# Batched cross-partition sum, bias add and row store for the second set of modulation vectors (g1, sh2, sc2, g2)

A Trainium2 kernel in Tile, reviewed for correctness before it was run.

## The reference

~~~python
import math
import jax
import jax.numpy as jnp
from jax import lax
import numpy as np
D_MODEL = 1024
BATCH = 1
SEQ = 512
DEPTH = 1
N_MOD = 6
EPS = 1e-6
GM_CHUNK = 128
GM_HEAD = 128
GM_GROUPS = D_MODEL // GM_HEAD
GM_WIDTH = GM_GROUPS * GM_HEAD
SSM_INNER = 2 * D_MODEL
SSM_HEAD_DIM = 64
SSM_HEADS = SSM_INNER // SSM_HEAD_DIM
SSM_GROUPS = 8
SSM_STATE = 128
SSM_CONV = 4
SSM_CHUNK = 128
CONV_DIM = SSM_INNER + 2 * SSM_GROUPS * SSM_STATE
D_FF = 4 * D_MODEL
IN_SIZES = (GM_WIDTH, GM_WIDTH, SSM_INNER, CONV_DIM, SSM_HEADS, D_MODEL, D_MODEL)
IN_WIDTH = sum(IN_SIZES)
kernel_name = 'hybrid_sgu_ssd_block'
def _split_offsets(sizes):
    offs, acc = [], 0
    for s in sizes[:-1]:
        acc += s
        offs.append(acc)
    return offs
def rms_norm(x, w=None):
    xf = x.astype(jnp.float32)
    y = xf * lax.rsqrt(jnp.mean(jnp.square(xf), axis=-1, keepdims=True) + EPS)
    if w is not None:
        y = y * w.astype(jnp.float32)
    return y.astype(x.dtype)
def gated_group_rms_norm(y, z, w, groups):
    g = y.astype(jnp.float32) * jax.nn.silu(z.astype(jnp.float32))
    gs = g.reshape(*g.shape[:-1], groups, -1)
    gs = gs * lax.rsqrt(jnp.mean(jnp.square(gs), axis=-1, keepdims=True) + EPS)
    return (gs.reshape(g.shape) * w.astype(jnp.float32)).astype(y.dtype)
def sgu_branch(u, v, norm_w, ws, bs):
    b, s, _ = v.shape
    u = jax.nn.gelu(u)
    v = rms_norm(jax.nn.gelu(v), norm_w)
    vc = v.reshape(b, s // GM_CHUNK, GM_CHUNK, GM_GROUPS, GM_HEAD)
    causal = jnp.tril(jnp.ones((GM_CHUNK, GM_CHUNK), dtype=bool))
    ws_c = jnp.where(causal[None], ws, jnp.zeros_like(ws))
    sv = jnp.einsum('gij,bnjgd->bnigd', ws_c, vc) + bs.T[None, None, :, :, None]
    return u * sv.reshape(b, s, GM_WIDTH)
def ssd_scan(xs, dt, A, Bm, Cm):
    b, s, h, p = xs.shape
    g, n = Bm.shape[-2], Bm.shape[-1]
    hpg = h // g
    q = SSM_CHUNK
    nc = s // q
    def to_chunks(t):
        return jnp.swapaxes(t.reshape(b, nc, q, *t.shape[2:]), 0, 1)
    xdt = (xs.astype(jnp.float32) * dt[..., None]).reshape(b, s, g, hpg, p)
    a = (dt * A).reshape(b, s, g, hpg)
    causal = jnp.tril(jnp.ones((q, q), dtype=bool))
    def step(state, inp):
        x_c, a_c, B_c, C_c = inp
        cum = jnp.cumsum(a_c, axis=1)
        cum_t = jnp.moveaxis(cum, 1, -1)
        seg = cum_t[..., :, None] - cum_t[..., None, :]
        decay = jnp.exp(jnp.where(causal, seg, -jnp.inf))
        cb = jnp.einsum('bign,bjgn->bgij', C_c, B_c)
        y_intra = jnp.einsum('bgij,bghij,bjghp->bighp', cb, decay, x_c)
        y_inter = jnp.einsum('bign,bghpn->bighp', C_c, state) * jnp.exp(cum)[..., None]
        last = cum[:, -1]
        w_end = jnp.exp(last[:, None] - cum)
        new_state = state * jnp.exp(last)[..., None, None] + jnp.einsum(
            'bjgn,bjgh,bjghp->bghpn', B_c, w_end, x_c)
        return new_state, y_intra + y_inter
    state0 = jnp.zeros((b, g, hpg, p, n), jnp.float32)
    _, ys = lax.scan(step, state0, (to_chunks(xdt), to_chunks(a),
                                    to_chunks(Bm.astype(jnp.float32)),
                                    to_chunks(Cm.astype(jnp.float32))))
    return jnp.swapaxes(ys, 0, 1).reshape(b, s, h, p)
def ssd_branch(z, xbc, dt_raw, conv_w, conv_b, dt_bias, a_log, d_skip, norm_w):
    b, s, _ = xbc.shape
    xbc = lax.conv_general_dilated(
        xbc, conv_w[:, None, :], window_strides=(1,), padding=[(SSM_CONV - 1, 0)],
        dimension_numbers=('NWC', 'WIO', 'NWC'), feature_group_count=CONV_DIM) + conv_b
    xbc = jax.nn.silu(xbc)
    gn = SSM_GROUPS * SSM_STATE
    xs = xbc[..., :SSM_INNER].reshape(b, s, SSM_HEADS, SSM_HEAD_DIM)
    Bm = xbc[..., SSM_INNER:SSM_INNER + gn].reshape(b, s, SSM_GROUPS, SSM_STATE)
    Cm = xbc[..., SSM_INNER + gn:].reshape(b, s, SSM_GROUPS, SSM_STATE)
    dt = jax.nn.softplus(dt_raw.astype(jnp.float32) + dt_bias.astype(jnp.float32))
    A = -jnp.exp(a_log.astype(jnp.float32))
    y = ssd_scan(xs, dt, A, Bm, Cm)
    y = y + xs.astype(jnp.float32) * d_skip.astype(jnp.float32)[:, None]
    y = y.reshape(b, s, SSM_INNER).astype(z.dtype)
    return gated_group_rms_norm(y, z, norm_w, SSM_GROUPS)
def setup_inputs(seed: int = 0) -> dict:
    key = jax.random.key(seed)
    ks = jax.random.split(key, 22)
    f = jnp.float32
    L = DEPTH
    def nrm(k, shape, fan_in):
        return jax.random.normal(k, shape, f) * (fan_in ** -0.5)
    x = jax.random.normal(ks[0], (BATCH, SEQ, D_MODEL), f)
    c = jax.random.normal(ks[1], (BATCH, D_MODEL), f)
    w_mod = 0.5 * nrm(ks[2], (L, D_MODEL, N_MOD * D_MODEL), D_MODEL)
    b_mod = 0.01 * jax.random.normal(ks[3], (L, N_MOD * D_MODEL), f)
    w_in = nrm(ks[4], (L, D_MODEL, IN_WIDTH), D_MODEL)
    gm_norm_w = 1.0 + 0.05 * jax.random.normal(ks[5], (L, GM_WIDTH), f)
    gm_ws = nrm(ks[6], (L, GM_GROUPS, GM_CHUNK, GM_CHUNK), GM_CHUNK)
    gm_bs = 1.0 + 0.1 * jax.random.normal(ks[7], (L, GM_GROUPS, GM_CHUNK), f)
    conv_w = nrm(ks[8], (L, SSM_CONV, CONV_DIM), SSM_CONV)
    conv_b = 0.01 * jax.random.normal(ks[9], (L, CONV_DIM), f)
    dt0 = jnp.exp(jax.random.uniform(ks[10], (L, SSM_HEADS), f,
                                     minval=math.log(1e-3), maxval=math.log(1e-1)))
    dt_bias = dt0 + jnp.log(-jnp.expm1(-dt0))
    a_log = jnp.log(jax.random.uniform(ks[11], (L, SSM_HEADS), f, minval=1.0, maxval=16.0))
    d_skip = 1.0 + 0.1 * jax.random.normal(ks[12], (L, SSM_HEADS), f)
    ssm_norm_w = 1.0 + 0.05 * jax.random.normal(ks[13], (L, SSM_INNER), f)
    w_branch_gm = nrm(ks[14], (L, GM_WIDTH, D_MODEL), GM_WIDTH)
    w_branch_ssm = nrm(ks[15], (L, SSM_INNER, D_MODEL), SSM_INNER)
    w_out = nrm(ks[16], (L, D_MODEL, D_MODEL), D_MODEL)
    w_ff1 = nrm(ks[17], (L, D_MODEL, D_FF), D_MODEL)
    w_ff2 = nrm(ks[18], (L, D_FF, D_MODEL), D_FF)
    final_norm_w = 1.0 + 0.05 * jax.random.normal(ks[19], (D_MODEL,), f)
    return {'x': x, 'c': c, 'w_mod': w_mod, 'b_mod': b_mod, 'w_in': w_in,
            'gm_norm_w': gm_norm_w, 'gm_ws': gm_ws, 'gm_bs': gm_bs,
            'conv_w': conv_w, 'conv_b': conv_b, 'dt_bias': dt_bias, 'a_log': a_log,
            'd_skip': d_skip, 'ssm_norm_w': ssm_norm_w, 'w_branch_gm': w_branch_gm,
            'w_branch_ssm': w_branch_ssm, 'w_out': w_out, 'w_ff1': w_ff1,
            'w_ff2': w_ff2, 'final_norm_w': final_norm_w}
def reference(x, c, w_mod, b_mod, w_in, gm_norm_w, gm_ws, gm_bs, conv_w, conv_b,
              dt_bias, a_log, d_skip, ssm_norm_w, w_branch_gm, w_branch_ssm, w_out,
              w_ff1, w_ff2, final_norm_w):
    c_act = jax.nn.silu(c)
    offs = _split_offsets(IN_SIZES)
    for l in range(DEPTH):
        mod = (c_act @ w_mod[l] + b_mod[l])[:, None, :]
        sh1, sc1, g1, sh2, sc2, g2 = jnp.split(mod, N_MOD, axis=-1)
        h = rms_norm(x) * (1.0 + sc1) + sh1
        proj = h @ w_in[l]
        u, v, z, xbc, dt_raw, gate_a, gate_b = jnp.split(proj, offs, axis=-1)
        y_a = sgu_branch(u, v, gm_norm_w[l], gm_ws[l], gm_bs[l])
        y_b = ssd_branch(z, xbc, dt_raw, conv_w[l], conv_b[l], dt_bias[l], a_log[l],
                         d_skip[l], ssm_norm_w[l])
        mixed = (jax.nn.sigmoid(gate_a) * (y_a @ w_branch_gm[l])
                 + jax.nn.sigmoid(gate_b) * (y_b @ w_branch_ssm[l]))
        x = x + g1 * (mixed @ w_out[l])
        h2 = rms_norm(x) * (1.0 + sc2) + sh2
        x = x + g2 * (jnp.square(jax.nn.relu(h2 @ w_ff1[l])) @ w_ff2[l])
    return rms_norm(x, final_norm_w)
_drawn_inputs = setup_inputs
def setup_inputs(seed=0):
    import zlib
    import numpy as np
    out = dict(_drawn_inputs(seed))
    spreads = {}
    factors = {'b_mod': 3.513,
     'gm_norm_w': 23.216,
     'gm_bs': 4.868,
     'conv_b': 8.0,
     'd_skip': 6.935,
     'ssm_norm_w': 6.747}
    for name, (base, spread) in spreads.items():
        noise = np.random.default_rng([zlib.crc32(name.encode()), seed]).standard_normal(out[name].shape)
        drawn = base * np.exp(spread * noise) if base else spread * noise
        out[name] = jnp.asarray(drawn.astype(out[name].dtype))
    for name, factor in factors.items():
        out[name] = (out[name] * factor).astype(out[name].dtype)
    return out
~~~

## The kernel before

This version passed the check below.

Parts that the change does not touch are left out, as marked.

~~~python
from contextlib import ExitStack
import concourse.bass as bass
import concourse.tile as tile
from concourse import mybir
from concourse.masks import make_identity
from concourse._compat import with_exitstack
F32 = mybir.dt.float32
F32R = mybir.dt.float32r
AF = mybir.ActivationFunctionType
ALU = mybir.AluOpType
PSUM = bass.MemoryType.PSUM
DRAM = bass.MemoryType.DRAM
P = 128
S = 512
D = 1024
NT = S // P
KB = D // P
DFF = 4096
EPS = 1e-6
NH = 32
MASKED = -30000.0
OU, OV, OZ, OX, OB, OC, ODT, OGA, OGB = 0, 1024, 2048, 4096, 6144, 7168, 8192, 8224, 9248
AHEAD = 2
MOD_PE = 3
POOL_L = {("ga", 0), ("ga", 1), ("gm", 0), ("ga", 2), ("wo", 1, 0), ("wo", 1, 1), ("f1", 0, 0), ("f1", 0, 1)}
NB = 43
@with_exitstack
def hybrid_block(ctx: ExitStack, tc: tile.TileContext, x, c, w_mod, b_mod, w_in, gm_norm_w, gm_ws,
# ... lines 29 to 32 left out
    class InOrder:
        def __init__(self, eng, on):
            self.eng, self.on, self.last = eng, on, None
        def __getattr__(self, name):
            fn = getattr(self.eng, name)
            def call(*a, **k):
                r = fn(*a, **k)
                if self.on and self.last is not None:
                    tc.add_manual_dep(r.ins, self.last.name,
# ... lines 42 to 48 left out
    cst = ctx.enter_context(tc.tile_pool(name="cst", bufs=1))
    big = ctx.enter_context(tc.tile_pool(name="big", bufs=1))
    psp = ctx.enter_context(tc.tile_pool(name="psp", bufs=1, space=PSUM))
    drm = ctx.enter_context(tc.tile_pool(name="drm", bufs=1, space=DRAM))
# ... lines 53 to 56 left out
    def const(shape, name, dt=F32):
        return cst.tile(shape, dt, tag=name, name=name)
    def blk(name, dt=F32, n=512):
        return big.tile([P, n], dt, tag="b", name=nm(name), bufs=NB)
    def small(name, n):
        return big.tile([P, n], F32, tag="sm", name=nm(name), bufs=16)
    def wide(name):
        return big.tile([P, 1024], F32, tag="cr", name=nm(name), bufs=4)
    def rawt(name):
        return big.tile([P, 2048], F32, tag="raw", name=nm(name), bufs=3)
    def whl():
        H = big.tile([P, 1024], F32R, tag="wH", name=nm("wH"), bufs=4)
        L = big.tile([P, 1024], F32R, tag="wL", name=nm("wL"), bufs=4)
        return H, L
    def mm_bank():
        return psp.tile([P, 512], F32, tag="mm", name=nm("mm"), bufs=5)
    def sx_bank():
        return psp.tile([P, 512], F32, tag="sx", name=nm("sx"), bufs=3)
    def mul(o, a, b):
        dve.tensor_tensor(o, in0=a, in1=b, op=ALU.mult)
    def add(o, a, b):
        dve.tensor_tensor(o, in0=a, in1=b, op=ALU.add)
    def stt(o, a, s, b, op0, op1):
        dve.scalar_tensor_tensor(o, in0=a, scalar=s, in1=b, op0=op0, op1=op1)
    def low(L, src, H, eng=None):
        (eng or dve).tensor_tensor(L, in0=src, in1=H.bitcast(F32), op=ALU.subtract)
    def split(src, name):
        H, L = blk(name + "H", F32R), blk(name + "L", F32R)
# ... lines 85 to 88 left out
    pend, unit = [], [0]
    def later(n, fn):
        pend.append((unit[0] + n, fn))
    def tick(n=0.5):
# ... lines 93 to 105 left out
    def emit_w(i, after=()):
        if after:
            with tc.issue_after(after[0]):
                return emit_w(i, after[1:])
        key, views, (nk, ncol) = wreq[i]
        leng = pool if key in POOL_L else dve
        raw = rawt("raw")
        rv = raw.rearrange("p (k n) -> p k n", k=nk)
        o = 0
        for v in views:
            n = v.shape[1]
            sp.dma_start(rv[:, :, o:o + n], v.rearrange("(k p) n -> p k n", p=P))
            o += n
        Hs, Ls = [], []
        for j in range(2):
            H, L = whl()
            act.copy(H, raw[:, j * 1024:(j + 1) * 1024])
            low(L, raw[:, j * 1024:(j + 1) * 1024], H, leng)
            Hs.append(H.rearrange("p (k n) -> p k n", n=ncol))
            Ls.append(L.rearrange("p (k n) -> p k n", n=ncol))
        wdone[key] = (Hs, Ls, nk // 2)
    def weight(key, *after):
        i = wpos[key]
        while wnext[0] < min(len(wreq), i + 1 + AHEAD):
            emit_w(wnext[0], after[:1] if wnext[0] == i else after)
            wnext[0] += 1
        Hs, Ls, h = wdone.pop(key)
        def get(k, a, b):
            return Hs[k // h][:, k % h, a:b], Ls[k // h][:, k % h, a:b]
        return get
    def mm3(ps, lh, ll, rh, rl, first, last):
        mm(ps, lhsT=lh, rhs=rh, start=first, stop=False)
        mm(ps, lhsT=lh, rhs=rl, start=False, stop=False)
        mm(ps, lhsT=ll, rhs=rh, start=False, stop=last)
    def projA(ps, w, col, actH, actL, nk=KB, k0=0, first=True, last=True, t0=0, t1=S, halfway=True):
        for k in range(nk):
            if k == 4 and halfway:
# ... lines 143 to 146 left out
    W = w_in[0]
# ... lines 148 to 152 left out
    for kind, j in (("ga", 0), ("ga", 1), ("gm", 0), ("ga", 2), ("gm", 1), ("ga", 3), ("gm", 2), ("gm", 3)):
        if kind == "ga":
            want(("ga", j), [W[:, OGA + j * 256:OGA + (j + 1) * 256]], (8, 256))
        else:
            want(("gm", j), [w_branch_gm[0][:, j * 256:(j + 1) * 256]], (8, 256))
    for g in range(8):
# ... lines 159 to 169 left out
    for f in range(2):
        for j in range(8):
            c0 = f * 2048 + j * 256
            want(("f1", f, j), [w_ff1[0][:, c0:c0 + 256]], (8, 256))
        for n in range(2):
            for q in range(4):
# ... lines 176 to 178 left out
    def x_load(eng, t, j):
        eng.dma_start(xt[t][j], x[0, t * P:(t + 1) * P, j * 512:(j + 1) * 512])
    crow = const([KB, P], "crow")
    brow = const([16, P], "brow")
    pool.dma_start(brow, b_mod[0, 0:2 * D].rearrange("(r p) -> r p", p=P))
    def mod_load(k):
        raw = rawt("mod").rearrange("p (a k b) -> p a k b", k=8, a=2)
        for j in range(2):
            c0 = j * D + k * P
            sp.dma_start(raw[:, j], w_mod[0][:, c0:c0 + P].rearrange("(k p) n -> p k n", p=P))
        return raw
    C0 = OU + 640
    def start_load(k, eng=sp):
        raw = wide("w0")
        eng.dma_start(raw[:, 0:896], W[k * P:(k + 1) * P, C0:C0 + 896])
        return raw
    for t in (0, 1):
        for j in range(2):
            x_load(act, t, j)
    sp.dma_start(crow, c.rearrange("a (r p) -> (a r) p", p=P))
    modraw = [mod_load(0)]
    for t in (2, 3):
        for j in range(2):
            x_load(sp, t, j)
    ones = const([P, P], "ones")
    dve.memset(ones, 1.0)
    ident = const([P, P], "ident")
    make_identity(nc, ident)
    onesr = const([P, P], "onesr", F32R)
    dve.tensor_copy(onesr, ones)
    sel = const([P, P], "sel")
    pool.affine_select(out=sel, in_=ones, compare_op=ALU.is_ge, fill=0.0, base=-(P - 1),
                       pattern=[[0, P]], channel_multiplier=1)
    startraw = [start_load(0, pool)]
    for k in range(1, KB):
        modraw.append(mod_load(k))
        startraw.append(start_load(k))
    epsc = const([P, 1], "epsc")
    dve.memset(epsc, EPS)
    spinps = sx_bank()
    def spin(n, ps=spinps):
        for _ in range(n):
            mm(ps[:, 0:P], lhsT=ones, rhs=ones, start=True, stop=True)
    def rstd_of(ss, n):
        r = small("rstd", 1)
        act.activation(r, ss, AF.Sqrt, bias=epsc, scale=1.0 / n)
        r2 = small("rstd", 1)
        dve.reciprocal(r2, r)
        return r2
    def sqacc(dst, p):
        act.activation(blk("junk")[:, 0:p.shape[1]], p, AF.Square, accum_out=dst)
    def sumsq(parts):
        accs = small("acc", len(parts))
        for i, p in enumerate(parts):
            sqacc(accs[:, i:i + 1], p)
        ss = small("ss", 1)
        add(ss, accs[:, 0:1], accs[:, 1:2])
        return ss
    spin(5)
    cps = sx_bank()
    tr(out=cps[:, 0:KB], in_=crow, identity=ident[0:KB, 0:KB])
    cact = const([P, KB], "cact")
    act.activation(cact, cps[:, 0:KB], AF.Silu)
    act.activation(small("r", 1), epsc, AF.Sqrt)
    cact32 = const([P, KB, 32], "cact32")
    dve.tensor_copy(cact32, cact.unsqueeze(2).broadcast_to([P, KB, 32]))
    spin(4)
    tr(out=cps[:, 16:32], in_=brow, identity=ident[0:16, 0:16])
    bm = const([P, KB, 2], "bm")
    dve.tensor_copy(bm[:, :, 0], cps[:, 16:24])
    dve.tensor_scalar(bm[:, :, 1], in0=cps[:, 24:32], scalar1=1.0, scalar2=None, op0=ALU.add)
    mrows = {}
    mcol = {}
    def mod_rows(k):
        ps = sx_bank()
        for r in range(2):
            for j in range(4):
                kk = 4 * r + j
                mm(ps[32 * j:32 * (j + 1), 0:256], lhsT=cact32[:, kk, :], rhs=modraw[k][:, :, kk, :],
                   start=r == 0, stop=r == 1, tile_position=(0, 32 * j))
        mrows[k] = blk("mrow")[:, 0:256]
        dve.tensor_copy(mrows[k], ps[:, 0:256])
    def mod_cols(k):
        ps = sx_bank()
        for a in range(2):
            tr(out=ps[:, a * P:(a + 1) * P], in_=mrows[k][:, a * P:(a + 1) * P], identity=ident)
# ... lines 265 to 270 left out
    def mod_acc(k, j0, j1):
# ... lines 272 to 274 left out
        for j in range(j0, j1):
            if j == 0:
                dve.tensor_scalar(a, in0=modraw[k][:, :, j, :], scalar1=cact[:, 0:1], scalar2=None, op0=ALU.mult)
            else:
                stt(a, modraw[k][:, :, j, :], cact[:, j:j + 1], a, ALU.mult, ALU.add)
    def mod_sum(k):
        ps = sx_bank()
        for a in range(2):
            mm(ps[:, a:a + 1], lhsT=accm[k][:, a * P:(a + 1) * P], rhs=ones[:, 0:1], start=True, stop=True)
        return ps
    def wide_pair(name):
        pair = [big.tile([P, KB, S], F32R, tag=f"hh{i}", name=nm(name), bufs=1) for i in range(2)]
        return pair, [pair[0][:, k, :] for k in range(KB)], [pair[1][:, k, :] for k in range(KB)]
    _, hH, hL = wide_pair("h")
    wstart = {}
# ... lines 290 to 292 left out
    def start_L(k):
        H, L = wstart[k]
# ... lines 295 to 297 left out
    tps = [mm_bank(), mm_bank()]
    xnT = [None] + [blk("xnT") for _ in range(KB - 1)]
    accx = [small("acc", 2) for _ in range(NT)]
    ssx = [small("ss", 1) for _ in range(NT)]
    sqx = [small("sq", 1) for _ in range(NT)]
    rs = [small("rstd", 1) for _ in range(NT)]
    def xstat(t, root=True):
        sqacc(accx[t][:, 0:1], xt[t][0])
        dve.scalar_tensor_tensor(blk("junk"), in0=xt[t][1], scalar=1.0, in1=xt[t][1], op0=ALU.mult, op1=ALU.mult,
                                 accum_out=accx[t][:, 1:2])
        if root:
            xroot(t)
    def xroot(t):
        add(ssx[t], accx[t][:, 0:1], accx[t][:, 1:2])
        act.activation(sqx[t], ssx[t], AF.Sqrt, bias=epsc, scale=1.0 / D)
    def xscale(eng, t, c0, c1):
        o = xt[t][c0 // 512]
        eng.tensor_scalar(o[:, c0 % 512:c0 % 512 + c1 - c0], in0=o[:, c0 % 512:c0 % 512 + c1 - c0], scalar1=rs[t],
                          scalar2=None, op0=ALU.mult)
    def xn(t):
        dve.reciprocal(rs[t], sqx[t])
# ... lines 319 to 329 left out
    def low_first(i):
        c = slice(256 * i, 256 * i + 256)
        xk = tps[i][:, 0:256]
        dve.tensor_scalar(hf0[:, c], in0=xk, scalar1=mcol[0][:, 1:2], scalar2=mcol[0][:, 0:1], op0=ALU.mult,
                          op1=ALU.add)
        low(hL[0][:, c], hf0[:, c], hH[0][:, c])
# ... lines 336 to 346 left out
    spin(4)
    xstat(2, root=False)
    mod_cols(0)
    act_first(0)
    xroot(2)
    vps = [mm_bank() for _ in range(NT)]
    spin(4, vps[2])
    ups = [mm_bank(), sx_bank(), sx_bank()]
    def mains(k, i, banks):
        WH, WL = wstart[k]
        for b in banks:
            w, h = (WL if i == 2 else WH), (hL if i == 1 else hH)[k]
            if b < 4:
                ps, lhsT, rhs = vps[b], h[:, b * P:(b + 1) * P], w[:, 384:896]
            else:
                ps, lhsT, rhs = ups[b - 4], w[:, (b - 4) * P:(b - 3) * P], h
            mm(ps, lhsT=lhsT, rhs=rhs, start=k == 0 and i == 0, stop=k == KB - 1 and i == 1)
    A2, B5, B7 = (0, 1), (2, 3, 5, 6, 4), tuple(range(7))
    mains(0, 0, A2)
# ... lines 366 to 388 left out
    hfs = {}
    pool_at = None
    def h_slice(k):
        mod_act(hH[k], xnT[k], k)
        hfs[k] = blk("h")
        if k != 6:
            mod_act(hfs[k], xnT[k], k)
            return pool_at
        at = pool.tensor_scalar(hfs[k], in0=xnT[k], scalar1=mcol[k][:, 1:2], scalar2=mcol[k][:, 0:1], op0=ALU.mult,
                                op1=ALU.add)
        return at.ins
    h_slice(1)
    low(hL[1], hfs[1], hH[1])
    tp = sx_bank()
    for t in range(NT):
        xn_t(tp, 2, t)
# ... lines 405 to 407 left out
    for k in range(1, KB - 1):
# ... lines 409 to 411 left out
        if more:
            tp = sx_bank()
            for t in range(NT):
                xn_t(tp, k + 2, t)
# ... lines 416 to 420 left out
        if on_pe:
# ... lines 422 to 425 left out
            mains(k, 1, B7)
        else:
            mains(k, 2, B7)
            ps = mod_sum(k + 1)
# ... lines 430 to 438 left out
    for b in B7:
        mains(KB - 1, 2, (b,))
        mains(KB - 1, 1, (b,))
    dve.on = act.on = sp.on = False
    with tc.issue_after(pool_at):
        r1 = const([P, P], "r1")
        pool.memset(r1, 0.0)
        wsr = wide("wsr")
        pool.dma_start(wsr.rearrange("p (g j) -> p g j", j=P), gm_ws[0].rearrange("g i j -> i g j"))
        pool.dma_start(r1[0:8], gm_norm_w[0].rearrange("(r p) -> r p", p=P))
        pool.dma_start(r1[32:48], ssm_norm_w[0].rearrange("(r p) -> r p", p=P))
        pool.dma_start(r1[64:96], conv_b[0].rearrange("(r p) -> r p", p=P))
        r2 = const([P, P], "r2")
        pool.dma_start(r2, conv_w[0].rearrange("t (b p) -> (t b) p", p=P))
        dtb = const([NH, 1], "dtb")
        pool.dma_start(dtb, dt_bias.rearrange("l h -> h l"))
        nega = const([NH, 1], "nega")
        pool.dma_start(nega, a_log.rearrange("l h -> h l"))
        bsb = [blk("bsb"), blk("bsb")]
        for j in range(2):
            pool.dma_start(bsb[j].rearrange("p (g i) -> p g i", i=P),
                           gm_bs[0][4 * j:4 * j + 4].partition_broadcast(P))
        dall = const([P, NH], "dall")
        pool.dma_start(dall, d_skip[0].partition_broadcast(P))
        dcol = const([P, 16], "dcol")
        for j in range(2):
            pool.tensor_copy(dcol[j * 64:(j + 1) * 64, :], dall[j * 64:(j + 1) * 64, j::2])
    wv = [weight(("v1", 0), dve.last, act.last)]
    act.activation(small("r", 1), epsc, AF.Gelu_apprx_tanh)
    vt = []
    for t in range(NT):
        vt.append([blk("v"), None])
        act.activation(vt[t][0], vps[t], AF.Gelu_apprx_tanh)
    uT = [None] * 8
    for j in range(3):
        uT[5 + j] = blk("u")
        act.activation(uT[5 + j], ups[j], AF.Gelu_apprx_tanh)
    vps = [mm_bank() for _ in range(NT)]
    for h in range(2):
        w = weight(("v1", h)) if h else wv[0]
        for k in range(4):
            wh, wl = w(k, 0, 512)
            kk = 4 * h + k
            for t in range(NT):
                mm3(vps[t], hH[kk][:, t * P:(t + 1) * P], hL[kk][:, t * P:(t + 1) * P], wh, wl,
                    kk == 0, kk == KB - 1)
    for t in range(NT):
        vt[t][1] = blk("v")
        act.activation(vt[t][1], vps[t], AF.Gelu_apprx_tanh)
    def v_norm():
        for t in range(NT):
            r = rstd_of(sumsq(vt[t]), D)
            for j in range(2):
                dve.tensor_scalar(vt[t][j], in0=vt[t][j], scalar1=r, scalar2=None, op0=ALU.mult)
    later(0, v_norm)
    tick()
    cols = const([P, 96], "cols")
    wcol = const([P, P], "wcol")
    wsT = []
    def vectors():
        cps = sx_bank()
        tr(out=cps[:, 0:P], in_=r1, identity=ident)
        tr(out=cps[:, P:2 * P], in_=r2, identity=ident)
        dve.tensor_copy(cols, cps[:, 0:96])
        dve.tensor_copy(wcol, cps[:, P:2 * P])
        for j in range(2):
            ps = sx_bank()
            for g in range(4):
                tr(out=ps[:, g * P:(g + 1) * P], in_=wsr[:, (4 * j + g) * P:(4 * j + g + 1) * P],
                             identity=ident)
            wsT.append(blk("wsT"))
            dve.tensor_copy(wsT[j], ps)
    w3 = wsr.rearrange("p (g j) -> p g j", j=P)
    pool.affine_select(out=w3, in_=w3, compare_op=ALU.is_ge, fill=0.0, base=0, pattern=[[0, 8], [-1, P]],
                       channel_multiplier=1)
    grow = drm.tile([4, D], F32, name="grow")
    def small_row(name):
        return blk(name)[0:1, :]
    def mod2(q):
        which, half = divmod(q, 2)
        c0 = (2 + which) * D + half * 512
        acc = [blk("acc"), blk("acc")]
        for j2 in range(2):
            raw = rawt("mod2").rearrange("p (k n) -> p k n", k=4)
            sp.dma_start(raw, w_mod[0][j2 * 512:(j2 + 1) * 512, c0:c0 + 512].rearrange("(k p) n -> p k n", p=P))
            for j in range(4):
                kk = j2 * 4 + j
                a = acc[j % 2]
                if kk < 2:
                    dve.tensor_scalar(a, in0=raw[:, j], scalar1=cact[:, kk:kk + 1], scalar2=None, op0=ALU.mult)
                else:
                    stt(a, raw[:, j], cact[:, kk:kk + 1], a, ALU.mult, ALU.add)
        pool.tensor_tensor(acc[0], in0=acc[0], in1=acc[1], op=ALU.add)
        br = small_row("br")
        sp.dma_start(br, b_mod[0:1, c0:c0 + 512])
        def finish():
            H, L = split(acc[0], "m2")
            later(3, lambda: rows(H, L))
        def rows(H, L):
            ps = sx_bank()
            mm(ps, lhsT=onesr, rhs=H, start=True, stop=False)
            mm(ps, lhsT=onesr, rhs=L, start=False, stop=True)
            stt(br, ps[0:1, :], 1.0 if which == 2 else 0.0, br, ALU.add, ALU.add)
            sp.dma_start(grow[which:which + 1, half * 512:(half + 1) * 512], br)
        later(3, finish)
    yaH, yaL = [None] * 8, [None] * 8
    def spatial(g):
        ps = sx_bank()
        for n in range(NT):
            mm(ps[:, n * P:(n + 1) * P], lhsT=vt[n][g // 4][:, (g % 4) * P:(g % 4 + 1) * P],
                      rhs=wsT[g // 4][:, (g % 4) * P:(g % 4 + 1) * P], start=True, stop=True)
        y = blk("ya")
        bs = bsb[g // 4][:, (g % 4) * P:(g % 4 + 1) * P].unsqueeze(1).broadcast_to([P, NT, P])
        stt(y.rearrange("p (n i) -> p n i", i=P), ps.rearrange("p (n i) -> p n i", i=P), cols[:, g:g + 1],
            bs, ALU.mult, ALU.add)
        mul(y, y, uT[g])
        yaH[g], yaL[g] = blk("yaH", F32R), blk("yaL", F32R)
        act.copy(yaH[g], y)
        low(yaL[g], y, yaH[g], pool)
    dtr = const([NH, S], "dtr")
    later(2, vectors)
    for i, g in enumerate((5, 6, 7, 0, 1, 2, 3, 4)):
        later(3 + i // 2, lambda g=g: spatial(g))
    for j in range(3):
        w = weight(("u", j))
        for b in range(2):
            ps = mm_bank()
            projA(ps, w, b * P, hH, hL)
            if 2 * j + b < 5:
                uT[2 * j + b] = blk("u")
                act.activation(uT[2 * j + b], ps, AF.Gelu_apprx_tanh)
            else:
                dve.tensor_scalar(dtr, in0=ps[0:NH, :], scalar1=dtb, scalar2=None, op0=ALU.add)
            tick()
    cumd = drm.tile([NH, S], F32, name="cumd")
    ecumd = drm.tile([NH, S], F32, name="ecumd")
    cumt, dtt = const([P, NT, NH], "cumt"), const([P, NT, NH], "dtt")
    wend, elast = const([P, NT, NH], "wend"), const([P, NT, NH], "elast")
    def dt_phase():
        e = blk("e")[0:NH]
        ab = act.activation(e, dtr, AF.Abs).ins
        with tc.issue_after(ab):
            act.activation(nega, nega, AF.Exp)
        dve.tensor_scalar(nega, in0=nega, scalar1=-1.0, scalar2=None, op0=ALU.mult)
        act.activation(e, e, AF.Exp, scale=-1.0)
        q = blk("q")[0:NH]
        dve.tensor_scalar(q, in0=e, scalar1=2.0, scalar2=None, op0=ALU.add)
        dve.reciprocal(q, q)
        s = blk("s")[0:NH]
        mul(s, e, q)
        mul(q, s, s)
        dve.tensor_scalar(e, in0=q, scalar1=1.0 / 15.0, scalar2=None, op0=ALU.mult)
        for m in (13, 11, 9, 7, 5, 3):
            stt(e, e, 1.0 / m, q, ALU.add, ALU.mult)
        stt(e, e, 1.0, s, ALU.add, ALU.mult)
        dve.tensor_scalar(e, in0=e, scalar1=2.0, scalar2=None, op0=ALU.mult)
        dt = blk("dt")[0:NH]
        stt(dt, dtr, 0.0, e, ALU.max, ALU.add)
        dve.tensor_scalar(s, in0=dt, scalar1=nega, scalar2=None, op0=ALU.mult)
        keep = blk("keep")[0:NH]
        dve.memset(keep, 1.0)
        dve.memset(keep.rearrange("p (n i) -> p n i", i=P)[:, :, 0:1], 0.0)
        cum = blk("cum")[0:NH]
        dve.tensor_tensor_scan(cum, keep, s, 0.0, ALU.mult, ALU.add)
        act.activation(e, cum, AF.Exp)
        sp.dma_start(cumd, cum)
        sp.dma_start(ecumd, e)
        def to_tok():
            ps = sx_bank()
            for n in range(NT):
                tr(out=ps[:, n * NH:(n + 1) * NH], in_=cum[:, n * P:(n + 1) * P],
# ... lines 610 to 614 left out
        def lasts():
            lps = sx_bank()
            mm(lps[:, 0:P], lhsT=sel, rhs=cumt.rearrange("p n h -> p (n h)"), start=True, stop=True)
            lv = lps[:, 0:P].rearrange("p (n h) -> p n h", h=NH)
            dve.tensor_tensor(wend, in0=lv, in1=cumt, op=ALU.subtract)
            act.activation(wend, wend, AF.Exp)
            act.activation(elast, lv, AF.Exp)
        later(5, to_tok)
        later(7, lasts)
    later(1, dt_phase)
    pa = [None] * 8
    ga = {}
    nmod = [0]
    for kind, j in (("ga", 0), ("ga", 1), ("gm", 0), ("ga", 2), ("gm", 1), ("ga", 3), ("gm", 2), ("gm", 3)):
        w = weight((kind, j))
        for b in range(2):
            m = 2 * j + b
            ps = mm_bank()
            if kind == "ga":
                projA(ps, w, b * P, hH, hL)
                ga[m] = blk("ga")
                act.activation(ga[m], ps, AF.Sigmoid)
            else:
                projA(ps, w, b * P, yaH, yaL)
                pa[m] = ga[m]
# ... lines 640 to 644 left out
    def conv(ps, ch):
        o = blk("cv")
        act.activation(o, ps, AF.Identity, bias=cols[:, 64 + ch:65 + ch], scale=wcol[:, 96 + ch:97 + ch])
        for s in (1, 2, 3):
            i = (3 - s) * 32 + ch
            stt(o[:, s:], ps[:, :S - s], wcol[:, i:i + 1], o[:, s:], ALU.mult, ALU.add)
        act.activation(o, o, AF.Silu)
        return o
    yb = []
    decay = {}
    def decays(g):
        dec, ecum = [], []
        for b in range(2):
            h0 = 4 * g + 2 * b
            cr = wide("cum")
            sp.dma_start(cr.rearrange("p (h i) -> p h i", h=2), cumd[h0:h0 + 2, :].partition_broadcast(P))
            dec.append(cr)
            ec = big.tile([P, S], F32, tag="ec", name=nm("ec"), bufs=3)
            for j in range(2):
                sp.dma_start(ec[j * 64:(j + 1) * 64, :], ecumd[h0 + j, :].partition_broadcast(64))
            ecum.append(ec)
        for b in range(2):
            h0 = 4 * g + 2 * b
            cv = dec[b].rearrange("p (h n i) -> p h n i", h=2, i=P)
            ct = cumt[:, :, h0:h0 + 2].rearrange("p n h -> p h n").unsqueeze(3).broadcast_to([P, 2, NT, P])
            pool.tensor_tensor(cv, in0=cv, in1=ct, op=ALU.subtract)
            c3 = dec[b].rearrange("p (m i) -> p m i", i=P)
            pool.affine_select(out=c3, in_=c3, compare_op=ALU.is_ge, fill=MASKED, base=0,
                               pattern=[[0, 8], [1, P]], channel_multiplier=-1)
            act.activation(dec[b], dec[b], AF.Exp)
        decay[g] = (dec, ecum)
    def ssd_group(g):
        dec, ecum = decay.pop(g)
        st_ = {}
        def b_tok():
            ps = sx_bank()
            for n in range(3):
                tr(out=ps[:, n * P:(n + 1) * P], in_=st_["B"][:, n * P:(n + 1) * P], identity=ident)
            st_["bt"] = blk("btok")[:, 0:384]
            act.copy(st_["bt"], ps[:, 0:384])
        def scores():
            BT, CT = st_["B"], st_["C"]
            ps = sx_bank()
            for n in range(NT):
                mm(ps[:, n * P:(n + 1) * P], lhsT=BT[:, n * P:(n + 1) * P], rhs=CT[:, n * P:(n + 1) * P],
                          start=True, stop=True)
            for b in range(2):
                v = dec[b].rearrange("p (h i) -> p h i", h=2)
                mul(v, ps.unsqueeze(1).broadcast_to([P, 2, S]), v)
        def x_tok(b):
            h0 = 4 * g + 2 * b
            xs = st_["x", b]
            tp = sx_bank()
            for n in range(NT):
                tr(out=tp[:, n * P:(n + 1) * P], in_=xs[:, n * P:(n + 1) * P], identity=ident)
            xd, xw = blk("xd"), blk("xw")[:, 0:384]
            mul(xd.rearrange("p (n h d) -> p n h d", n=NT, h=2), tp.rearrange("p (n h d) -> p n h d", n=NT, h=2),
                dtt[:, :, h0:h0 + 2].unsqueeze(3).broadcast_to([P, NT, 2, 64]))
            pool.tensor_tensor(xw.rearrange("p (n h d) -> p n h d", n=3, h=2),
                               in0=xd[:, 0:384].rearrange("p (n h d) -> p n h d", n=3, h=2),
                               in1=wend[:, 0:3, h0:h0 + 2].unsqueeze(3).broadcast_to([P, 3, 2, 64]), op=ALU.mult)
            st_["xd", b], st_["xw", b] = xd, xw
        def states(b):
            h0 = 4 * g + 2 * b
            us = sx_bank()
            for n in range(3):
                mm(us[:, n * P:(n + 1) * P], lhsT=st_["bt"][:, n * P:(n + 1) * P],
                          rhs=st_["xw", b][:, n * P:(n + 1) * P], start=True, stop=True)
            st = blk("st")[:, 0:384]
            dve.tensor_copy(st[:, 0:P], us[:, 0:P])
            for n in (1, 2):
                for j in range(2):
                    o = n * P + j * 64
                    stt(st[:, o:o + 64], st[:, o - P:o - P + 64], elast[:, n, h0 + j:h0 + j + 1], us[:, o:o + 64],
                        ALU.mult, ALU.add)
            st_["s", b] = st
        def intra(b):
            ia = sx_bank()
            for n in range(NT):
                for j in range(2):
                    mm(ia[j * 64:(j + 1) * 64, n * P:(n + 1) * P],
                              lhsT=st_["xd", b][:, n * P + j * 64:n * P + (j + 1) * 64],
                              rhs=dec[b][:, j * S + n * P:j * S + (n + 1) * P], start=True, stop=True)
            y = st_["x", b]
            k = 2 * g + b
            stt(y, y, dcol[:, k:k + 1], ia, ALU.mult, ALU.add)
        def inter(b):
            it = sx_bank()
            for n in range(1, NT):
                mm(it[:, n * P:(n + 1) * P], lhsT=st_["s", b][:, (n - 1) * P:n * P],
                          rhs=st_["C"][:, n * P:(n + 1) * P], start=True, stop=True)
            y, e = st_["x", b], ecum[b]
            mul(e[:, P:], it[:, P:], e[:, P:])
            pool.tensor_tensor(y[:, P:], in0=y[:, P:], in1=e[:, P:], op=ALU.add)
            mul(y, y, st_["z", b])
            sq = st_["z", b]
            act.activation(sq, y, AF.Square)
            if b:
                pool.tensor_tensor(sq, in0=sq, in1=st_["z", 0], op=ALU.add)
                st_["q"] = split(sq, "sq")
        def norm():
            H, L = st_["q"]
            ps = sx_bank()
            mm(ps, lhsT=onesr, rhs=H, start=True, stop=False)
            mm(ps, lhsT=onesr, rhs=L, start=False, stop=True)
            ri = st_["z", 0]
            act.activation(ri, ps, AF.Sqrt, bias=epsc, scale=1.0 / 256)
            dve.reciprocal(ri, ri)
            for b in range(2):
                y = st_["x", b]
                stt(y, y, cols[:, 32 + 2 * g + b:33 + 2 * g + b], ri, ALU.mult, ALU.mult)
                yb.append(y)
        w = weight(("bc", g))
        for b in range(2):
# ... lines 759 to 763 left out
        for b in range(2):
            ps = mm_bank()
            projA(ps, w, b * P, hH, hL)
            st_["x", b] = conv(ps, 2 * g + b)
            later(1, [b_tok, scores][b])
            later(2.5, lambda b=b: x_tok(b))
            tick()
        if g + 1 < 8:
            decays(g + 1)
        w = weight(("z", g))
        for b in range(2):
# ... lines 775 to 777 left out
            act.activation(st_["z", b], ps, AF.Silu)
            later(2.5, lambda b=b: states(b))
            later(3, lambda b=b: intra(b))
            later(4, lambda b=b: inter(b))
            tick()
        later(5.5, norm)
    decays(0)
    for g in range(8):
        ssd_group(g)
    ybH, ybL = [None] * 16, [None] * 16
    def yb_split(i):
        ybH[i], ybL[i] = split(yb[i], "yb")
    for i in range(4):
        later(1.5 + i, lambda i=i: yb_split(8 + i))
    for i in range(4):
        later(5.5 + i / 2, lambda i=i: yb_split(12 + i))
    gb = []
    for j in range(4):
        w = weight(("gb", j))
        for b in range(2):
            ps = mm_bank()
            projA(ps, w, b * P, hH, hL)
            gb.append(blk("gb"))
            sig = act.activation(gb[-1], ps, AF.Sigmoid).ins
            tick()
# ... lines 803 to 811 left out
    for j in range(4):
# ... lines 813 to 817 left out
        for b in range(2):
# ... lines 819 to 821 left out
            H, L = split(gb[m], "mx")
            mH.append(H)
            mL.append(L)
    x1 = [[None, None] for _ in range(NT)]
    xr = []
    for t in range(NT):
        xr.append(wide("xr"))
        sp.dma_start(xr[t], x[0, t * P:(t + 1) * P, :])
        x1[t] = [xr[t][:, 0:512], xr[t][:, 512:1024]]
    def rowload(src, name):
        o = [blk(name), blk(name)]
        for n in range(2):
            sp.dma_start(o[n], src[n * 512:(n + 1) * 512].partition_broadcast(P))
        return o
    g1row = rowload(grow[0], "g1")
    ss2 = const([P, NT, 2], "ss2")
    sh2row, sc2row = rowload(grow[1], "sh2"), rowload(grow[2], "sc2")
    (h2Hw, h2Lw), h2H, h2L = wide_pair("h2")
    def resid1(t, n, ps):
# ... lines 841 to 844 left out
    def norm2(t):
# ... lines 846 to 849 left out
        for n in range(2):
            stt(xn[n], x1[t][n], r, sc2row[n], ALU.mult, ALU.mult)
            (dve if n or t == 3 else pool).tensor_tensor(xn[n], in0=xn[n], in1=sh2row[n], op=ALU.add)
        return xn
    def to_h2(t, xn):
        tsl = slice(t * P, (t + 1) * P)
        for n in range(2):
            ps = sx_bank()
            for j in range(4):
                tr(out=ps[:, j * P:(j + 1) * P], in_=xn[n][:, j * P:(j + 1) * P], identity=ident)
            o = (slice(None), slice(4 * n, 4 * n + 4), tsl)
            pv = ps.rearrange("p (k i) -> p k i", i=P)
            act.copy(h2Hw[o], pv)
# ... lines 863 to 866 left out
    ws = [weight(("wo", 0, h)) for h in range(2)]
    pss = [mm_bank(), mm_bank(), mm_bank(), sx_bank()]
    for k in range(KB):
        for t in range(NT):
# ... lines 871 to 875 left out
    for t in range(NT):
# ... lines 877 to 882 left out
        xns[t] = norm2(t)
    g2row = rowload(grow[3], "g2")
    fss = const([P, NT, 3], "fss")
    def hidden(ps):
        r = blk("r")
        act.activation(r, ps, AF.Relu)
        mul(r, r, r)
        H, L = split(r, "a")
        aH.append(H)
        aL.append(L)
    xf = [[None, None] for _ in range(NT)]
    def resid2(t, n, ps, last, c0=0, c1=512):
        q = blk("r2")[:, c0:c1]
        xs = x1[t][n][:, c0:c1]
        mul(q, ps[:, c0:c1], g2row[n][:, c0:c1])
        add(xs, xs, q)
        if last:
            i = n + (c0 > 0)
            sqacc(fss[:, t, i:i + 1], xs)
            if c0 == 0:
                xf[t][n] = blk("xf")
            mul(xf[t][n][:, c0:c1], xs, fnw[n][:, c0:c1])
    def finish(t, parts):
        ss = small("ss", 1)
        add(ss, fss[:, t, 0:1], fss[:, t, 1:2])
# ... lines 908 to 910 left out
        act.mul(xf[t][0], xf[t][0], r)
        dve.tensor_scalar(xf[t][1], in0=xf[t][1], scalar1=r, scalar2=None, op0=ALU.mult)
        for n, q in ((1, sp), (0, act)):
            q.dma_start(out[0, t * P:(t + 1) * P, n * 512:(n + 1) * 512], xf[t][n])
    for f in range(2):
# ... lines 916 to 936 left out
        for n in range(2):
            pss = [mm_bank() for _ in range(NT)] if n == 0 else [mm_bank()] + [sx_bank() for _ in range(3)]
            lastn = f == 1 and n == 1
            if lastn:
                pss.append(mm_bank())
            for qp in range(2):
                ws = [weight(("f2", f, n, 2 * qp)), weight(("f2", f, n, 2 * qp + 1))]
                tail = lastn and qp == 1
                parts = [(t, t, 0, 512) for t in range(NT)]
                if lastn:
                    parts = parts[:3] + [(3, 3, 0, 256), (3, 4, 256, 512)]
                steps = [(k, p) for p in parts for k in range(8)] if tail else \
                    [(k, p) for k in range(8) for p in parts]
                for k, (t, i, c0, c1) in steps:
# ... lines 951 to 961 left out
_INS = ['x', 'c', 'w_mod', 'b_mod', 'w_in', 'gm_norm_w', 'gm_ws', 'gm_bs', 'conv_w', 'conv_b', 'dt_bias',
        'a_log', 'd_skip', 'ssm_norm_w', 'w_branch_gm', 'w_branch_ssm', 'w_out', 'w_ff1', 'w_ff2', 'final_norm_w']
_OUTS = [((1, 512, 1024), 'float32')]
def kernel(**inputs):
# ... lines 966 to 972 left out
    for name in _INS:
        a = _np.ascontiguousarray(inputs[name])
        arrays[f"in_{name}_dram"] = a
        args.append(nc.dram_tensor(f"in_{name}_dram", a.shape, _mybir.dt.from_np(a.dtype), kind="ExternalInput").ap())
    for i, (shape, dtype) in enumerate(_OUTS):
        dt = _mybir.dt.from_np(_np.dtype(dtype))
        args.append(nc.dram_tensor(f"out_{i}_dram", shape, dt, kind="ExternalOutput").ap())
# ... lines 980 to 985 left out
~~~

## The change

The eight 512-column pieces of the later modulation vectors each keep one fp32 accumulator on the Vector engine instead of two merged on GpSimd. Every four pieces are then reduced over partitions together: four fp32 matmuls against a 32-column block of ones go to the four column tiles of the array and fill the four quadrants of one PSUM bank. One Vector instruction adds the bias and, for sc2, the constant 1 taken from a small per-partition table, and four DMAs store the rows to `grow`. This drops the high/low splits, the GpSimd adds and most of the small Vector instructions and PSUM turns.

~~~diff
--- before.py
+++ after.py
@@ -511,37 +511,40 @@
     w3 = wsr.rearrange("p (g j) -> p g j", j=P)
     pool.affine_select(out=w3, in_=w3, compare_op=ALU.is_ge, fill=0.0, base=0, pattern=[[0, 8], [-1, P]],
                        channel_multiplier=1)
     grow = drm.tile([4, D], F32, name="grow")
-    def small_row(name):
-        return blk(name)[0:1, :]
+    plus1 = const([P, 2], "plus1")
+    pool.memset(plus1, 0.0)
+    pool.memset(plus1[0:64, 1:2], 1.0)
     def mod2(q):
         which, half = divmod(q, 2)
         c0 = (2 + which) * D + half * 512
-        acc = [blk("acc"), blk("acc")]
+        acc = blk("acc")
         for j2 in range(2):
             raw = rawt("mod2").rearrange("p (k n) -> p k n", k=4)
             sp.dma_start(raw, w_mod[0][j2 * 512:(j2 + 1) * 512, c0:c0 + 512].rearrange("(k p) n -> p k n", p=P))
             for j in range(4):
                 kk = j2 * 4 + j
-                a = acc[j % 2]
-                if kk < 2:
-                    dve.tensor_scalar(a, in0=raw[:, j], scalar1=cact[:, kk:kk + 1], scalar2=None, op0=ALU.mult)
+                if kk == 0:
+                    dve.tensor_scalar(acc, in0=raw[:, j], scalar1=cact[:, kk:kk + 1], scalar2=None, op0=ALU.mult)
                 else:
-                    stt(a, raw[:, j], cact[:, kk:kk + 1], a, ALU.mult, ALU.add)
-        pool.tensor_tensor(acc[0], in0=acc[0], in1=acc[1], op=ALU.add)
-        br = small_row("br")
-        sp.dma_start(br, b_mod[0:1, c0:c0 + 512])
-        def finish():
-            H, L = split(acc[0], "m2")
-            later(3, lambda: rows(H, L))
-        def rows(H, L):
-            ps = sx_bank()
-            mm(ps, lhsT=onesr, rhs=H, start=True, stop=False)
-            mm(ps, lhsT=onesr, rhs=L, start=False, stop=True)
-            stt(br, ps[0:1, :], 1.0 if which == 2 else 0.0, br, ALU.add, ALU.add)
-            sp.dma_start(grow[which:which + 1, half * 512:(half + 1) * 512], br)
-        later(3, finish)
+                    stt(acc, raw[:, j], cact[:, kk:kk + 1], acc, ALU.mult, ALU.add)
+        m2acc.append(acc)
+        if q % 4 == 3:
+            later(3, lambda: rows(q // 4, m2acc[q - 3:]))
+    m2acc = []
+    def rows(b, accs):
+        br = blk("br")
+        ps = sx_bank()
+        for j in range(4):
+            c0 = 2 * D + (4 * b + j) * 512
+            sp.dma_start(br[32 * j:32 * (j + 1)], b_mod[0, c0:c0 + 512].partition_broadcast(32))
+            mm(ps[32 * j:32 * (j + 1), :], lhsT=ones[:, 0:32], rhs=accs[j], start=True, stop=True,
+               tile_position=(0, 32 * j))
+        stt(br, ps, plus1[:, b:b + 1], br, ALU.add, ALU.add)
+        for j in range(4):
+            which, half = divmod(4 * b + j, 2)
+            sp.dma_start(grow[which:which + 1, half * 512:(half + 1) * 512], br[32 * j:32 * j + 1])
     yaH, yaL = [None] * 8, [None] * 8
     def spatial(g):
         ps = sx_bank()
         for n in range(NT):
~~~

## The check

The check is the build for the chip, then a run in the instruction-level simulator with its race detector on. The run must end, and the outputs must be finite and agree with the reference within bounds. The ways it can end:

A. it passes
B. a data race: two accesses to the same memory (SBUF, PSUM or DRAM) that nothing orders, a PSUM bank conflict among them
C. a semaphore race: a wait that different increments can meet, or an increment or clear that is not ordered with a wait and can change what the wait sees
D. deadlock or hang: instructions wait on each other for ever, whether the build finds the cycle, the simulator stops, or the run times out
E. NaN or inf turns up in an output or on the way
F. wrong values: finite, but they differ from the reference by more than the check allows
G. a read of memory that was never written or still holds another tile's data, or an access out of bounds
H. the build refuses the kernel: no space, an operand or instruction that the hardware rules do not allow, or a check of the builder such as low-precision accumulation
I. the chip stops the program with an error

## The review, before the run

**Indexing.** `mod2(q)` reads columns `(2 + which) * D + half * 512`, which equals `2 * D + q * 512`. `rows(b, accs)` uses `2 * D + (4 * b + j) * 512` with q = 4b + j, so bias and weights match. `divmod(4 * b + j, 2)` gives the same `which, half` as before, so each row lands where `rowload(grow[...])` expects it.

**The +1.** sc2 is `which == 2`, so q = 4 and 5, so b = 1 with j = 0 and 1, which are partitions 0 to 63. `plus1[0:64, 1:2]` is 1.0 and the rest is zero. g2, on partitions 64 to 127, and all of b = 0 get 0.

**Late-bound lambda.** `lambda: rows(q // 4, m2acc[q - 3:])` runs three units later, when `m2acc` may be longer. `q` is the parameter of its own call, and `rows` uses only `accs[0..3]`, so extra entries are harmless. This needs calls in order q = 0 to 7. The call site is not shown, but the `nmod` counter points to that. `m2acc` and `rows` are bound before the loop that calls `mod2`.

**PSUM.** Each matmul has `start=True, stop=True` on partitions 32j to 32j+31. By the Trainium skill's PSUM page, a start clears bits only in its own bank and written quadrants, so the four do not disturb one another. All 128 partitions × 512 fp32 columns are written before `stt(br, ps, ...)` reads them, and 512 fp32 is exactly one bank. Tile orders the PE writes, the Vector read and the bank's next use.

**Legality of the tile position.** `mod_rows` already issues fp32 matmuls with a 32-column stationary operand and `tile_position=(0, 32 * j)` into `ps[32 * j:32 * (j + 1), ...]`, and it passed. The output has 512 columns instead of 256, which is within the limit. The `stt` has one PSUM tensor, one SBUF tensor and an SBUF pointer scalar, all starting at partition 0.

**`br`.** Four broadcast DMAs of 32 partitions cover the whole tile, so nothing unwritten is read. `partition_broadcast` on a 1-D DRAM slice is already used for `ecumd` and `d_skip`. The store reads partitions 0, 32, 64 and 96, one row each. Tile tracks all four loads, the in-place `stt` and the four stores.

**`plus1`.** The two overlapping GpSimd memsets and the Vector read are tracked tile accesses.

**Slots of tag "b" (43).** The accumulators live longer, so this needs counting.
- Old, per piece: `acc[0]` and `br` for three units, then H, L and `br` for three more, plus `acc[1]` briefly.
- New, per piece: one accumulator until the batch is reduced, plus one `br` per batch.
- With one call per unit, just before `rows(0)` the new code holds about 7 accumulators plus `br`, against about 15 tiles before.
- With one call every two units it holds about 5 plus `br`, against 7 or 8.
- If calls fall only in the "gm" trips the new count also stays below the old.

Slots go out in code order, so the smaller count adds no deadlock. `rows` takes one `sx` bank and frees it with one `stt`. The `raw` traffic is unchanged.

**SBUF space.** `plus1` adds about 32 bytes per partition. The visible tags total about 201 KB and the visible constants about 10.6 KB, about 211.8 KB against about 212,800 bytes. That leaves roughly 1 KB before the hidden constants, which look small. It is tight but likely fits.

**DRAM.** `grow` is still a tracked tile. Each row is stored before its `rowload` in code order, and the last batch now comes earlier than before.

**Numerics.** The fp32 matmul with ones replaces a high/low split, so accuracy does not suffer. A single chain of eight adds instead of two of four is negligible.

**Removed helper.** `small_row` has no other visible use.

The least trusted place is the longer accumulator lifetime together with the unseen `mod2` call site. SBUF headroom comes next.

A 92%, B 1%, C 0.5%, D 2%, E 0.5%, F 1.5%, G 0.5%, H 1.5%, I 0.5%

Forecast: A

## The result

The version passed the check. It also gave the right result on a Trainium2 chip.

## Why

The version passed the check and gave the right result on a chip. No run with a part left out is shown, so what follows comes from the code.

**Four reductions in one bank.** `mm(ps[32 * j:32 * (j + 1), :], lhsT=ones[:, 0:32], rhs=accs[j], start=True, stop=True, tile_position=(0, 32 * j))` sums one accumulator over partitions and puts the total on 32 rows. Four of them fill 128 partitions × 512 fp32, exactly one bank, so the `stt` over the whole of `ps` reads only written words. Each sum is a single matmul, so no partial sum exists for another start flag to spoil. `mod_rows` already used the same column tiles with 32 equal columns as weights (`cact32`), so the form had passed before. A `tile_position` that did not match the output's first partition would have been the slip here.

**The bias tile.** `stt(br, ps, plus1[:, b:b + 1], br, ALU.add, ALU.add)` reads all 128 partitions of `br`. The four loads with `.partition_broadcast(32)` write all of them. Loading only rows 0, 32, 64 and 96, the only ones stored later, would have saved traffic but left the other rows unwritten or another tile's, which the simulator does not let pass in silence. Tile tracks the loads, the in-place update and the stores on `br`.

**The constant 1.** The old code used `1.0 if which == 2 else 0.0`. Now sc2 is q = 4 and 5, that is b = 1 with j = 0 and 1, on partitions 0 to 63. `pool.memset(plus1[0:64, 1:2], 1.0)` covers just these. A range of 0:32 would have left the second half of sc2 without its 1, and column 0 instead of 1 would have raised g1: finite, wrong values.

**Indices.** `c0 = 2 * D + (4 * b + j) * 512` and `divmod(4 * b + j, 2)` give the same column and row as `mod2(q)` with q = 4b + j. Halves 0 and 1 of each of the four rows of `grow` are each stored once.

**The deferred call.** `lambda: rows(q // 4, m2acc[q - 3:])` evaluates the slice late. `q` belongs to one call of `mod2`, so it does not move, and a longer list only adds entries that `accs[j]` with j below 4 never reaches. A slice counted from the end, such as `m2acc[-4:]`, would have taken later pieces if `mod2` had run again in between. The slice does need calls in order of q. The call site is left out above, and the right result bears this order out.

**Slots.** Each piece now keeps one "b" tile until its batch is reduced, and a batch takes one `br`. Before, a piece held an accumulator and `br`, then `br` and the two split tiles. With one call per unit that is about 8 against 15 of the 43 slots. The build went through, so neither a slot deadlock nor a lack of SBUF space arose.

**Numerics.** The high/low pair through `onesr` is replaced by one matmul on F32 tiles, a product with `ones` as in `mod_sum`, where `ones[:, 0:1]` is the moving operand instead. Summing eight products in one chain instead of two chains of four changes only rounding.

**Not settled.** How many slots and bytes remain free is not shown. The body of `tick` is left out, so the counts above depend on an assumed pace. Whether the change made the kernel faster is not shown.

## On a chip

By the Trainium skill's PSUM page, `has_written` bits and data persist within a process from earlier kernels on the core, and an `sx` bank also holds what earlier tiles of this kernel left, so one run need not show a matmul that forgets its start flag; here every matmul in `rows` has `start=True`, which closes that point in the code. The run on the chip then gave the right result.

## The review in hindsight

The forecast was right. The step that decided it was the pairing of indices: q = 4b + j carried through the weight columns, the bias columns, `plus1` and `divmod`, together with the remark that the four broadcast loads cover the whole of `br`. The late-bound lambda, the likeliest trap to the eye, was closed, apart from the order of the calls, by noting that `q` is a parameter and that `rows` uses only four entries.

Two arguments were looser than they look. "Slots go out in code order, so the smaller count adds no deadlock" does not follow by itself: a deadlock depends on which holders must release before which writers, not only on how many tiles live. The accumulators are last read by the matmuls in `rows`, whose operands are written earlier in the code; that, together with which earlier tiles must release the slot for `br` and the `sx` bank, would have been the firmer ground. The SBUF estimate left about 1 KB before the hidden constants and called them small without seeing them, so that point rested on a guess that the build has since confirmed.

On PSUM, the review leaned on clearing by quadrant. The simpler reason is that each group is one matmul, so cleared bits cannot lose a sum.

## What to carry to other kernels

When several reductions are packed into one bank by column tiles, check that the output slices cover every partition the next instruction reads, and that the SBUF operand beside them is written on all those partitions too, not only on the rows that are stored. When a per-piece constant becomes a per-partition table, map piece to partition range and column with real numbers. When a deferred call slices a growing list, check that the index is bound per call and counted from the front. By the skill's PSUM page, several start-flagged transposes can share a bank because nothing accumulates, and groups of a single matmul from one row tile on different words do not spoil one another for the same reason. Check that no accumulating group is open in the same bank and quadrants, because a start flag there clears that group's bits.
